# A change to a kernel

A Trainium2 kernel in Tile. Each change is traced through the code before it is run; then its result is given, and at the end why.

## The inputs

From the reference program:

~~~python
D_MODEL = 1024
BATCH = 1
SEQ = 256
DEPTH = 2
DEC_BATCH = 1
DEC_SEQ = 1024
PAST_LEN = 256
GRID_W = 64
POOL_WINDOWS = (2, 4, 8, 16)
N_POOL_GROUPS = len(POOL_WINDOWS)
POOL_WIDTH = D_MODEL // 4
POOL_GROUP = POOL_WIDTH // N_POOL_GROUPS
ATTN_WIDTH = D_MODEL // 2
N_HEADS = 4
V_DIM = ATTN_WIDTH // N_HEADS
QK_DIM = V_DIM // 2
Q_BLOCK = 128
ROPE_BASE = 10000.0
ROPE_AXIS_DIM = QK_DIM // 2
CHUNK = 128
SGU_WIDTH = D_MODEL // 4
SGU_GROUPS = 4
SGU_GROUP_DIM = SGU_WIDTH // SGU_GROUPS
QK_WIDTH = N_HEADS * 2 * QK_DIM
IN_WIDTH = POOL_WIDTH + 2 * QK_WIDTH + ATTN_WIDTH + 2 * SGU_WIDTH
MIX_WIDTH = POOL_WIDTH + ATTN_WIDTH + SGU_WIDTH
SPLITS = (POOL_WIDTH, POOL_WIDTH + QK_WIDTH, POOL_WIDTH + 2 * QK_WIDTH,
          POOL_WIDTH + 2 * QK_WIDTH + ATTN_WIDTH)
D_FF = -(-8 * D_MODEL // (3 * 256)) * 256
N_MOD = 6
EPS = 1e-6
kernel_name = "hybrid_pool_diffattn_sgu_prefix_dit_step"
~~~

The reference program's inputs, by name, type and shape:

~~~text
x_prompt: float32 [1, 256, 1024]
x_sample: float32 [1, 1024, 1024]
cache_k: float32 [1, 2, 256, 4, 128]
cache_v: float32 [1, 2, 256, 4, 128]
c: float32 [1, 1024]
c_ctx: float32 [1024]
norm1_g: float32 [2, 1024]
w_ada: float32 [2, 1024, 6144]
b_ada: float32 [2, 6144]
w_in: float32 [2, 1024, 2304]
w_pool: float32 [2, 4, 64, 64]
pool_scale: float32 [2, 256]
lam_q1: float32 [2, 64]
lam_k1: float32 [2, 64]
lam_q2: float32 [2, 64]
lam_k2: float32 [2, 64]
subln_g: float32 [2, 128]
sgu_norm_g: float32 [2, 256]
w_sgu: float32 [2, 4, 128, 128]
b_sgu: float32 [2, 4, 128]
w_out: float32 [2, 1024, 1024]
norm2_g: float32 [2, 1024]
w_ffn_in: float32 [2, 1024, 5632]
w_ffn_out: float32 [2, 2816, 1024]
final_g: float32 [1024]
~~~

## The kernel

This version passes the check below.

~~~python
import math
from contextlib import ExitStack
import numpy as np
import concourse.bass as bass
import concourse.bacc as bacc
import concourse.tile as tile
from concourse import mybir
from concourse.bass_utils import run_bass_kernel_spmd
F32 = mybir.dt.float32
F32R = mybir.dt.float32r
AF = mybir.ActivationFunctionType
ALU = mybir.AluOpType
AX = mybir.AxisListType
PSUM = bass.MemoryType.PSUM
DRAM = bass.MemoryType.DRAM
P = 128
D = 1024
KD = D // P
DEPTH = 2
SEQ = 256
DEC = 1024
T = SEQ + DEC
PAST = 256
NH = 4
DFF = 2816
NF = DFF // P
NKEY = PAST + DEC
GRID_W = 64
EPS = 1e-6
CH = ((0, 256), (256, 512), (768, 512))
COND = (0, 1, 1)
WINDOWS = (2, 4, 8, 16)
PADW = 8 + SEQ + 8 + DEC + 8
PADO = (8, 8 + SEQ + 8, 8 + SEQ + 8 + 512)
SWAP = [(i + 16) % 32 for i in range(32)]
C_N1, C_N2, C_NF = 0, 16, 32
C_ADA, C_PS, C_SUB, C_BS = 40, 136, 140, 142
C_IW, C_RT = 150, 152
NCOL = 152 + 2 * 16
def build(tc, d):
    nc = tc.nc
    V, S, G, PE = nc.vector, nc.scalar, nc.gpsimd, nc.tensor
    top = ExitStack()
    cp = top.enter_context(tc.tile_pool(name="cp", bufs=1))
    sm = top.enter_context(tc.tile_pool(name="sm", bufs=2))
    wp = top.enter_context(tc.tile_pool(name="wp", bufs=1))
    actp = top.enter_context(tc.tile_pool(name="actp", bufs=1))
    psb = top.enter_context(tc.tile_pool(name="psb", bufs=2, space=PSUM))
    dr = top.enter_context(tc.tile_pool(name="dr", bufs=1, space=DRAM))
    top.enter_context(tc.manual_schedule(engines={mybir.EngineType.PE}))
    uid = [0]
    def nm(s):
        uid[0] += 1
        return f"{s}_{uid[0]}"
    def opened(stack, name, **kw):
        return stack.enter_context(tc.tile_pool(name=nm(name), bufs=1, reuse_waits="tile", **kw))
    def psum(tag="b", pool=None):
        return (pool or psb).tile([P, 512], F32, tag=tag, name=nm("ps"))
    condr = cp.tile([P, KD, 2], F32, name="condr")
    nc.sync.dma_start(condr, d["condT"])
    cols = cp.tile([P, NCOL], F32, name="cols")
    nc.scalar.dma_start(cols, d["cols"])
    ident = cp.tile([P, P], F32, name="ident")
    nc.scalar.dma_start(ident, d["ident"])
    misc = cp.tile([P, 10], F32, name="misc")
    V.memset(misc[:, 0:2], 1.0 / D)
    V.memset(misc[:, 2:4], 1.0 / P)
    V.memset(misc[:, 4:5], EPS)
    V.memset(misc[:, 5:6], 0.0)
    ones_d, ones_e, epst, zerot = misc[:, 0:2], misc[:, 2:4], misc[:, 4:5], misc[:, 5:6]
    nlam = [misc[:, 6 + l:7 + l] for l in range(DEPTH)]
    subg = [misc[:, 8 + l:9 + l] for l in range(DEPTH)]
    mods = [cp.tile([P, 48, 2], F32, name=f"mod{l}") for l in range(DEPTH)]
    A1 = [cp.tile([P, KD, 2], F32, name=f"A1_{l}") for l in range(DEPTH)]
    A2 = [cp.tile([P, KD, 2], F32, name=f"A2_{l}") for l in range(DEPTH)]
    KS = [dr.tile([2, NH, P, SEQ + NKEY], F32R, name=f"KS{l}") for l in range(DEPTH)]
    QS = [dr.tile([2, NH, P, T], F32R, name=f"QS{l}") for l in range(DEPTH)]
    VS = [dr.tile([T, NH * P], F32, name=f"VS{l}") for l in range(DEPTH)]
    MS = [dr.tile([2, 4, P, T], F32R, name=f"MS{l}") for l in range(DEPTH)]
    XS = dr.tile([D, T], F32, name="XS")
    def ld(dst, src):
        nc.sync.dma_start(dst.bitcast(F32), src.bitcast(F32))
    def raw_slab(src):
        raw = wp.tile([P, 1024], F32, tag="raw", bufs=2, name=nm("raw"))
        nc.sync.dma_start(raw, src)
        return raw
    def split(hi, lo, src):
        S.copy(hi, src)
        V.tensor_sub(lo, src, hi.bitcast(F32))
    queue, ready = [], []
    def want(l):
        queue.extend(d["w_vuv"][l, 1, j] for j in range(4))
        queue.extend(d["w_in"][l, j] for j in range(2))
        queue.extend(d["w_vuv"][l, 0, j] for j in range(4))
        queue.extend(d["w_in"][l, 6 + h] for h in range(NH))
        queue.extend(d["w_in"][l, 2 + h] for h in range(NH))
        queue.extend(d["w_out"][l, m] for m in range(8))
        for f in range(NF + 1):
            if f < NF:
                queue.extend(d["w_fi"][l, f, i] for i in range(2))
            if f >= 2 and f % 2 == 0:
                queue.extend(d["w_fo"][l, (f - 2 + i) * P:(f - 1 + i) * P] for i in range(2))
    def fetch(n):
        while queue and len(ready) < n:
            raw = raw_slab(queue.pop(0))
            w = wp.tile([P, 2, 1024], F32R, tag="w", bufs=4, name=nm("w"))
            split(w[:, 0], w[:, 1], raw)
            ready.append(w)
    def load_w(n):
        fetch(4)
        return [ready.pop(0) for _ in range(n)]
    for l in range(DEPTH):
        want(l)
    def mm3(ps, ops):
        n = 3 * len(ops)
        i = 0
        for wh, wl, xh, xl in ops:
            for a, b in ((wl, xh), (wh, xl), (wh, xh)):
                PE.matmul(ps, lhsT=a, rhs=b, start=(i == 0), stop=(i == n - 1))
                i += 1
    def wslice(w, k):
        return w[:, 0, k * P:(k + 1) * P], w[:, 1, k * P:(k + 1) * P]
    def proj(ps, w, h):
        mm3(ps, [wslice(w, k) + (h[:, 0, k], h[:, 1, k]) for k in range(KD)])
    def act_tiles(nme, last=3):
        return [actp.tile([P, 2, KD, n], F32R, tag=f"act{c}", name=nm(nme))
                for c, (t0, n) in enumerate(CH[:last])]
    def rsqrt(r, t, v, eps, eps_col):
        S.activation(r, v, AF.Sqrt, bias=eps_col)
        V.reciprocal(r, r)
        V.scalar_tensor_tensor(t, in0=v, scalar=eps, in1=r, op0=ALU.add, op1=ALU.mult)
        V.scalar_tensor_tensor(t, in0=t, scalar=-0.5, in1=r, op0=ALU.mult, op1=ALU.mult)
        V.scalar_tensor_tensor(r, in0=t, scalar=1.5, in1=r, op0=ALU.add, op1=ALU.mult)
    def ada_first(pool):
        scond = pool.tile([P, KD, 32], F32, name="scond")
        V.memset(scond, 0.0)
        S.activation(scond[:, :, 0:2], condr, AF.Silu)
        ps = psum()
        for k in range(KD):
            for u in range(2):
                wt = pool.tile([P, 1024], F32, tag="adaw", bufs=5, name=nm("adaw"))
                nc.sync.dma_start(wt, d["w_ada0"][k * P:(k + 1) * P, u * 1024:(u + 1) * 1024])
                for i in range(2):
                    j = 2 * u + i
                    PE.matmul(ps[32 * j:32 * j + 32, :], lhsT=scond[:, k], rhs=wt[:, i * 512:(i + 1) * 512],
                              start=(k == 0), stop=(k == KD - 1), tile_position=(0, 32 * j))
        row = pool.tile([P, 512], F32, tag="nt", bufs=ntb[0], name=nm("adar"))
        S.copy(row, ps)
        pt = psb.tile([P, 4, 4, 32], F32, tag="b", name=nm("adat"))
        for t in range(4):
            PE.transpose(pt[:, t].rearrange("p a b -> p (a b)"), row[:, t * P:(t + 1) * P], ident)
        for q in range(2):
            V.tensor_add(mods[0][:, 0:16, q].rearrange("p (j t) -> p j t", t=4),
                         pt[:, :, :, q].rearrange("p t j -> p j t"),
                         cols[:, C_ADA:C_ADA + 16].rearrange("p (j t) -> p j t", t=4))
    def ada_cond(pool):
        condb = pool.tile([P, 2, D], F32, name=nm("condb"))
        nc.gpsimd.dma_start(condb, d["cond"].partition_broadcast(P))
        S.activation(condb, condb, AF.Silu)
        return condb
    def ada_row(l, j, condb):
        wt = raw_slab(d["w_adaT"][l, j])
        junk = psum()
        for q in range(2):
            acc = cols[:, C_ADA + l * 48 + j:C_ADA + l * 48 + j + 1]
            for u in range(2):
                o = mods[l][:, j, q:q + 1]
                V.tensor_tensor_reduce(
                    out=junk, in0=wt[:, u * 512:(u + 1) * 512], in1=condb[:, q, u * 512:(u + 1) * 512],
                    scale=1.0, scalar=acc, op0=ALU.mult, op1=ALU.add, accum_out=o)
                acc = o
    def gain(dst, l, col, g0):
        for q in range(2):
            V.scalar_tensor_tensor(
                dst[:, :, q], in0=mods[l][:, g0:g0 + KD, q], scalar=1.0,
                in1=cols[:, col:col + KD], op0=ALU.add, op1=ALU.mult)
    ntb = [2]
    class Norm:
        def __init__(self, tmp, acc, x, c):
            self.x, self.c, self.n = x, c, CH[c][1]
            self.acc, self.used = acc, set()
            self.tmp = lambda: tmp()[:, :self.n]
        def sq(self, k, eng):
            i = 0 if eng is G else 1
            if i not in self.used:
                self.used.add(i)
                S.activation(self.acc[i], self.x[:, k], AF.Square)
                return
            t = self.tmp()
            S.activation(t, self.x[:, k], AF.Square)
            eng.tensor_add(self.acc[i], self.acc[i], t)
        def sqs(self):
            for k in range(KD):
                self.sq(k, G if k in (0, 2, 5) else V)
        def stat(self):
            nt = self.n // P
            if len(self.used) == 2:
                V.tensor_add(self.acc[0], self.acc[0], self.acc[1])
            ps = psum()
            for i in range(nt):
                PE.transpose(ps[:, i * P:(i + 1) * P], self.acc[0][:, i * P:(i + 1) * P], ident)
            w = sm.tile([P, 3, 4], F32, tag="nst", name=nm("nst"))
            v, t = w[:, 0, :nt], w[:, 1, :nt]
            self.rs = w[:, 2, :nt]
            V.reduce_sum(t, ps[:, :self.n].rearrange("p (a b) -> p a b", b=P), axis=AX.X)
            V.tensor_scalar(v, t, 1.0 / D, EPS, op0=ALU.mult, op1=ALU.add)
            rsqrt(self.rs, t, v, 0.0, zerot)
        def rows(self):
            self.rb = psum()[:, :self.n]
            for i in range(self.n // P):
                PE.transpose(self.rb[:, i * P:(i + 1) * P], self.rs[:, i:i + 1].to_broadcast([P, P]), ident)
        def mod(self, h, l, Ag, sh0, ks=range(KD)):
            if ks[0] == 0:
                self.rows()
            q = COND[self.c]
            for k in ks:
                t = self.tmp()
                V.scalar_tensor_tensor(t, in0=self.x[:, k], scalar=Ag[l][:, k, q:q + 1], in1=self.rb,
                                       op0=ALU.mult, op1=ALU.mult)
                sh = mods[l][:, sh0 + k, q:q + 1]
                S.activation(h[:, 0, k], t, AF.Identity, bias=sh)
                V.scalar_tensor_tensor(h[:, 1, k], in0=t, scalar=sh, in1=h[:, 0, k].bitcast(F32),
                                       op0=ALU.add, op1=ALU.subtract)
    def norms(pool, xs, bufs=3):
        acc = pool.tile([P, 2, T], F32, tag="ft", bufs=bufs, name=nm("nacc"))
        def tmp():
            return pool.tile([P, 512], F32, tag="nt", bufs=ntb[0], name=nm("nt"))
        return [Norm(tmp, [acc[:, i, t0:t0 + n] for i in range(2)], xs[c], c) for c, (t0, n) in enumerate(CH)]
    def lam_setup(pool, l):
        lamv = pool.tile([P, 320], F32, tag="wsr", name=nm("lamv"))
        nc.gpsimd.dma_start(lamv[:, :256], d["lamv"][l].partition_broadcast(P))
        e = sm.tile([P, 2], F32, tag="le", name=nm("le"))
        for i in range(2):
            b = 2 * i * 64
            V.tensor_tensor_reduce(out=lamv[:, 256:], in0=lamv[:, b:b + 64], in1=lamv[:, b + 64:b + 128],
                                   scale=1.0, scalar=0.0, op0=ALU.mult, op1=ALU.add,
                                   accum_out=e[:, i:i + 1])
        S.activation(e, e, AF.Exp)
        li = 0.8 - 0.6 * math.exp(-0.3 * l)
        t = sm.tile([P, 1], F32, tag="lt", name=nm("lt"))
        V.tensor_sub(t, e[:, 0:1], e[:, 1:2])
        V.tensor_scalar(nlam[l], t, li, -1.0, op0=ALU.add, op1=ALU.mult)
        V.tensor_scalar_mul(subg[l], cols[:, C_SUB + l:C_SUB + l + 1], 1.0 - li)
    def scores(ps, kb, aq, m, q0, nkey, mid=None):
        for o in range(0, nkey, 512):
            if o == 1024 and mid:
                mid()
            n = min(512, nkey - o)
            for p in range(2):
                PE.matmul(ps[:, o:o + n], lhsT=aq[:, m, q0:q0 + P], rhs=kb[m][1 - p][:, o:o + n],
                          start=(p == 0), stop=(p == 1))
    def row_max(ps, st, m, nkey):
        V.reduce_max(st[:, m:m + 1], ps[:, :nkey], axis=AX.X, negate=True)
    def row_exp(E, ps, st, m, nkey):
        S.activation(E, ps[:, :nkey], AF.Exp, bias=st[:, m:m + 1], accum_out=st[:, 2 + m:3 + m])
    def combine(l, E, st):
        c = sm.tile([P, 2], F32, tag="ac", name=nm("ac"))
        V.reciprocal(c[:, 0:1], st[:, 3:4])
        V.scalar_tensor_tensor(c[:, 1:2], in0=st[:, 2:3], scalar=nlam[l], in1=c[:, 0:1],
                               op0=ALU.mult, op1=ALU.mult)
        V.scalar_tensor_tensor(E[0], in0=E[1], scalar=c[:, 1:2], in1=E[0], op0=ALU.mult, op1=ALU.add)
    def weigh(o, pt, vt, b, nb, nk):
        for i in range(nb):
            PE.matmul(o[:, :P], lhsT=pt[:, i * P:(i + 1) * P], rhs=vt(b + i),
                      start=(b + i == 0), stop=(b + i == nk - 1))
    def keep(pool, o, ps, ss):
        S.copy(o, ps[:, :P])
        j = pool.tile([P, P], F32, tag="oj", bufs=1, name=nm("oj"))
        S.activation(j, o, AF.Square, accum_out=ss)
    def out_scale(r, t, ss, s1):
        V.tensor_mul(t, s1, s1)
        V.tensor_scalar_mul(ss, ss, 1.0 / P)
        V.scalar_tensor_tensor(ss, in0=t, scalar=EPS, in1=ss, op0=ALU.mult, op1=ALU.add)
        rsqrt(r, t, ss, 0.0, zerot)
    def out_norm(l, o, r, hi, lo):
        ps = psum()
        for i in range(4):
            V.tensor_scalar_mul(o[:, i], o[:, i], r[:, i:i + 1])
            PE.transpose(ps[:, i * P:(i + 1) * P], o[:, i], ident)
        S.mul(hi, ps, subg[l])
        V.scalar_tensor_tensor(lo, in0=ps, scalar=subg[l], in1=hi.bitcast(F32), op0=ALU.mult, op1=ALU.subtract)
    def load_x(pools, src):
        out = []
        for c, (t0, n) in enumerate(CH):
            x = pools[c].tile([P, KD, n], F32, name=nm("x"))
            out.append((x, lambda x=x, t0=t0, n=n: nc.sync.dma_start(
                x, src[:, t0:t0 + n].rearrange("(k p) t -> p k t", p=P))))
        return [o[0] for o in out], [o[1] for o in out]
    xp = ExitStack()
    xpool = opened(xp, "xp")
    xs, go = load_x([xpool] * 3, d["xT"])
    go[1]()
    ns = norms(xpool, xs, 1)
    ns[1].sqs()
    hs = act_tiles("h1")
    ada_first(xpool)
    gain(A1[0], 0, C_N1, KD)
    ns[1].stat()
    ns[1].mod(hs[1], 0, A1, 0)
    uvw = load_w(4)
    go[0]()
    go[2]()
    ns[0].sqs()
    ns[2].sqs()
    hooks = {1: ns[0].stat, 2: lambda: ns[0].mod(hs[0], 0, A1, 0),
             4: ns[2].stat, 5: lambda: ns[2].mod(hs[2], 0, A1, 0)}
    for l in range(DEPTH):
        ab = ExitStack()
        ph = ExitStack()
        pas = ExitStack()
        pa = opened(pas, "pa", space=PSUM)
        def apsum():
            return pa.tile([P, 512], F32, tag="a", bufs=6, name=nm("pa"))
        def token_mm(w, c, i):
            ps = apsum()
            mm3(ps, [(hs[c][:, 0, k, i * P:(i + 1) * P], hs[c][:, 1, k, i * P:(i + 1) * P],
                      w[k // 2][:, 0, (k % 2) * 512:(k % 2 + 1) * 512],
                      w[k // 2][:, 1, (k % 2) * 512:(k % 2 + 1) * 512]) for k in range(KD)])
            return ps
        seq = (0, 1, 2) if l else (1, 0, 2)
        uv_order = [(c, i) for c in seq for i in range(CH[c][1] // P)]
        uv = {}
        for x in range(max(hooks) + 1):
            uv[uv_order[x]] = token_mm(uvw, *uv_order[x])
            if x in hooks:
                hooks[x]()
        xp.close()
        op = opened(ab, "op")
        ap = opened(ph, "ap")
        sub = ExitStack()
        gp = opened(sub, "gp")
        pp = opened(sub, "pp")
        cs = ExitStack()
        condb = ada_cond(opened(cs, "cb", side="right")) if l == 0 else None
        rows = list(range(2 * KD, 4 * KD)) if l == 0 else []
        def ada_some(n):
            for _ in range(min(n, len(rows))):
                ada_row(0, rows.pop(0), condb)
        sgg = gp.tile([P, 256], F32, name=nm("sgg"))
        nc.gpsimd.dma_start(sgg, d["sgu_g"][l].partition_broadcast(P))
        wsr = gp.tile([P, 4, P], F32, tag="wsr", name=nm("wsr"))
        nc.gpsimd.dma_start(wsr, d["w_sgu"][l])
        wsg = gp.tile([P, 2, 4, P], F32R, name=nm("wsg"))
        split(wsg[:, 0], wsg[:, 1], wsr)
        def stage(c, j, hl):
            t0, n = CH[c]
            for i in range(2):
                nc.gpsimd.dma_start(MS[l][i, j, :, t0:t0 + n], hl[:, i])
        gl, vn, vh = {}, {}, {}
        def uv_tile(c, i):
            if i == 0:
                gl[c] = gp.tile([P, 4, 512], F32, tag="gl", bufs=2, name=nm("gl"))
            ps = uv.pop((c, i)) if (c, i) in uv else token_mm(uvw, c, i)
            S.activation(gl[c][:, i], ps, AF.Gelu_apprx_tanh)
        def sgu_norm(c):
            nt = CH[c][1] // P
            g = gl[c]
            mv = sm.tile([P, 4, 2], F32, tag="smv", name=nm("smv"))
            for i in range(nt):
                bs = sm.tile([P, 6], F32, tag="sbs", name=nm("sbs"))
                V.bn_stats(bs, g[:, i, 256:512])
                V.bn_aggr(mv[:, i], bs)
            rs = sm.tile([P, 4], F32, tag="srs", name=nm("srs"))
            rt = sm.tile([P, 4], F32, tag="srt", name=nm("srt"))
            rsqrt(rs[:, :nt], rt[:, :nt], mv[:, :nt, 1], EPS, epst)
            vn[c] = gp.tile([P, 4, 256], F32, tag="vn", name=nm("vn"))
            for i in range(nt):
                V.tensor_scalar(vn[c][:, i], g[:, i, 256:512], mv[:, i, 0:1], rs[:, i:i + 1],
                                op0=ALU.subtract, op1=ALU.mult)
                G.tensor_mul(vn[c][:, i], vn[c][:, i], sgg)
            vh[c] = gp.tile([P, 2, 4, 256], F32R, tag="vh", name=nm("vh"))
            split(vh[c][:, 0, :nt], vh[c][:, 1, :nt], vn[c][:, :nt])
        def sgu_mix(c):
            nt = CH[c][1] // P
            for g in range(4):
                gs = slice(g * 64, (g + 1) * 64)
                ps = apsum().rearrange("p (a b) -> p a b", b=64)[:, :nt]
                mm3(ps, [(wsg[:, 0, g], wsg[:, 1, g], vh[c][:, 0, :nt, gs], vh[c][:, 1, :nt, gs])])
                V.scalar_tensor_tensor(vn[c][:, :nt, gs], in0=ps,
                                       scalar=cols[:, C_BS + l * 4 + g:C_BS + l * 4 + g + 1],
                                       in1=gl[c][:, :nt, gs], op0=ALU.add, op1=ALU.mult)
        def sgu_out(c):
            n = CH[c][1]
            for j in range(2):
                ps = apsum()
                for i in range(n // P):
                    PE.transpose(ps[:, i * P:(i + 1) * P], vn[c][:, i, j * P:(j + 1) * P], ident)
                ev = ap.tile([P, 2, 512], F32R, tag="ev", bufs=2, name=nm("ev"))[:, :, :n]
                split(ev[:, 0], ev[:, 1], ps[:, :n])
                stage(c, 2 + j, ev)
        px, psa, psb_ = {}, {}, {}
        def pool_proj(j, w, c):
            if c == 0:
                px[j] = pp.tile([P, PADW], F32, tag="xpd", name=nm("xpd"))
                G.memset(px[j], 0.0)
            ps = apsum()[:, :CH[c][1]]
            proj(ps, w, hs[c])
            S.copy(px[j][:, PADO[c]:PADO[c] + CH[c][1]], ps)
        halves = (slice(0, 64), slice(64, 128))
        def pool_sums(j):
            x = px[j]
            sa = psa[j] = pp.tile([P, PADW], F32, tag="sa", name=nm("sa"))
            sb = psb_[j] = pp.tile([P, PADW], F32, tag="sb", name=nm("sb"))
            V.tensor_add(sa[:, 1:PADW], x[:, 0:PADW - 1], x[:, 1:PADW])
            if j == 0:
                V.tensor_add(sb[64:, 2:PADW - 1], sa[64:, 1:PADW - 2], sa[64:, 3:PADW])
            else:
                V.tensor_add(sb[:, 2:PADW - 1], sa[:, 1:PADW - 2], sa[:, 3:PADW])
                V.tensor_add(sa[:, 4:PADW - 3], sb[:, 2:PADW - 5], sb[:, 6:PADW - 1])
                V.tensor_add(sb[64:, 8:PADW - 7], sa[64:, 4:PADW - 11], sa[64:, 12:PADW - 3])
            for half, s in zip(halves, (sa, sb)):
                rt = C_RT + j * 16
                for lo_, ln in ((PADO[0], SEQ), (PADO[1], DEC)):
                    V.tensor_mul(s[half, lo_:lo_ + 8], s[half, lo_:lo_ + 8], cols[half, rt:rt + 8])
                    V.tensor_mul(s[half, lo_ + ln - 8:lo_ + ln], s[half, lo_ + ln - 8:lo_ + ln],
                                 cols[half, rt + 8:rt + 16])
                V.scalar_tensor_tensor(s[half, 8:PADW - 8], in0=s[half, 8:PADW - 8],
                                       scalar=cols[half, C_IW + j:C_IW + j + 1],
                                       in1=x[half, 8:PADW - 8], op0=ALU.mult, op1=ALU.subtract)
        def pool_out(j, c):
            n = CH[c][1]
            scl = cols[:, C_PS + l * 2 + j:C_PS + l * 2 + j + 1]
            hl = ap.tile([P, 2, 512], F32R, tag="ev", bufs=2, name=nm("ph"))[:, :, :n]
            for half, s in zip(halves, (psa[j], psb_[j])):
                split(hl[half, 0], hl[half, 1], s[half, PADO[c]:PADO[c] + n])
            def fin():
                ps = apsum()[:, :n]
                mm3(ps, [(wpl[:, 0, j], wpl[:, 1, j], hl[:, 0], hl[:, 1])])
                ev = ap.tile([P, 2, 512], F32R, tag="ev", bufs=2, name=nm("ev"))[:, :, :n]
                S.mul(ev[:, 0], ps, scl)
                V.scalar_tensor_tensor(ev[:, 1], in0=ps, scalar=scl, in1=ev[:, 0].bitcast(F32),
                                       op0=ALU.mult, op1=ALU.subtract)
                stage(c, j, ev)
            return fin
        ca, cb, cc = seq
        n0 = len(uv)
        for x in range(n0):
            uv_tile(*uv_order[x])
        sgu_norm(ca)
        for x in range(n0, 10):
            uv_tile(*uv_order[x])
            if x == 6:
                lam_setup(gp, l)
                wpr = gp.tile([P, 2, P], F32, tag="wsr", name=nm("wpr"))
                nc.gpsimd.dma_start(wpr, d["w_pool"][l])
                wpl = gp.tile([P, 2, 2, P], F32R, name=nm("wpl"))
                split(wpl[:, 0], wpl[:, 1], wpr)
            ada_some(1)
            if x == 7:
                sgu_mix(ca)
            if x == 8:
                sgu_out(ca)
                sgu_norm(cb)
        w = load_w(1)[0]
        pool_proj(0, w, 0)
        pool_proj(0, w, 1)
        sgu_mix(cb)
        pool_proj(0, w, 2)
        sgu_out(cb)
        sgu_norm(cc)
        pool_sums(0)
        ada_some(1)
        w = load_w(1)[0]
        pool_proj(1, w, 0)
        pool_proj(1, w, 1)
        ada_some(1)
        sgu_mix(cc)
        for h in range(NH):
            ckr = gp.tile([P, PAST], F32, tag="wsr", name=nm("ckr"))
            nc.gpsimd.dma_start(ckr, d["ckT"][l, h])
            ckh = gp.tile([P, 2, PAST], F32R, tag="ckh", name=nm("ckh"))
            split(ckh[:, 0], ckh[:, 1], ckr)
            for i in range(2):
                nc.gpsimd.dma_start(KS[l][i, h, :, SEQ:SEQ + PAST], ckh[:, i])
        pool_proj(1, w, 2)
        sgu_out(cc)
        vw = load_w(4)
        nt_done = 0
        for c, (t0, n) in enumerate(CH):
            for i in range(n // P):
                ps = token_mm(vw, c, i)
                vt = ap.tile([P, 512], F32, tag="vt", bufs=2, name=nm("vt"))
                S.copy(vt, ps)
                nc.gpsimd.dma_start(VS[l][t0 + i * P:t0 + (i + 1) * P], vt)
                if c == 0:
                    nc.gpsimd.dma_start(d["nv"][l, i * P:(i + 1) * P], vt)
                if nt_done < 6:
                    if nt_done >= 1 and nt_done <= 3:
                        fin()
                    if nt_done < 3:
                        fin = pool_out(0, nt_done)
                    if nt_done == 3:
                        pool_sums(1)
                if nt_done >= 6:
                    if nt_done >= 7:
                        fin()
                    if nt_done < 9:
                        fin = pool_out(1, nt_done - 6)
                nt_done += 1
                ada_some(1)
        ada_some(len(rows))
        cs.close()
        sub.close()
        qp = opened(ph, "qp")
        kx = ExitStack()
        kp = opened(kx, "kp", side="right")
        cos = qp.tile([P, DEC], F32, name=nm("cos"))
        nc.sync.dma_start(cos, d["cos"])
        sin = qp.tile([P, DEC], F32, name=nm("sin"))
        nc.sync.dma_start(sin, d["sin"])
        def qk_evict(ps, h, c, isq):
            t0, n = CH[c]
            sc = 0.125 if isq else 1.0
            ev = ap.tile([P, 2, 512], F32R, tag="ev", bufs=2, name=nm("ev"))[:, :, :n]
            if c == 0:
                if not isq:
                    kr = ap.tile([P, 512], F32, tag="vt", bufs=2, name=nm("kr"))[:, :n]
                    S.copy(kr, ps)
                    nc.gpsimd.dma_start(d["nk"][l, h], kr)
                src = ps
            else:
                o = t0 - SEQ
                src = qp.tile([P, 512], F32, tag="qc", bufs=2, name=nm("qc"))
                V.tensor_mul(src, ps, cos[:, o:o + n])
                sh = qp.tile([P, 512], F32, tag="qs", bufs=2, name=nm("qs"))
                V.stream_shuffle(sh, ps, mask=SWAP)
                V.tensor_mul(sh, sh, sin[:, o:o + n])
                V.tensor_add(src, src, sh)
            S.mul(ev[:, 0], src, sc)
            V.scalar_tensor_tensor(ev[:, 1], in0=src, scalar=sc, in1=ev[:, 0].bitcast(F32),
                                   op0=ALU.mult, op1=ALU.subtract)
            for i in range(2):
                if isq:
                    nc.gpsimd.dma_start(QS[l][i, h, :, t0:t0 + n], ev[:, i])
                else:
                    k0 = 0 if c == 0 else PAST + t0
                    nc.gpsimd.dma_start(KS[l][i, h, :, k0:k0 + n], ev[:, i])
        def load_kb(pool, h, k0, n, tag, bufs):
            kb = []
            for m in range(2):
                row = []
                for i in range(2):
                    t = pool.tile([P, n], F32R, tag=tag, bufs=bufs, name=nm("kb"))
                    for r in range(2):
                        ld(t[r * 64:(r + 1) * 64], KS[l][i, h, m * 64:(m + 1) * 64, k0:k0 + n])
                    row.append(t)
                kb.append(row)
            return kb
        def load_q(h, t0):
            aq = kp.tile([P, 2, 256], F32R, tag="aq", bufs=2, name=nm("aq"))
            for m in range(2):
                for i in range(2):
                    ld(aq[i * 64:(i + 1) * 64, m], QS[l][i, h, m * 64:(m + 1) * 64, t0:t0 + 256])
            return aq
        cx = ExitStack()
        cxp = opened(cx, "cx")
        o_ctx = op.tile([P, 8, P], F32, tag="o", name=nm("o"))
        st_ctx = op.tile([P, 8, 4], F32, tag="st", name=nm("st"))
        var = op.tile([P, 2, NH, 8], F32, tag="var", name=nm("var"))
        rinv = op.tile([P, 2, NH, 8], F32, tag="rinv", name=nm("rinv"))
        vtmp = op.tile([P, 2, NH, 8], F32, tag="vtmp", name=nm("vtmp"))
        def ctx_scores(h):
            kb = load_kb(cxp, h, 0, SEQ, "kbp", 8)
            aq = load_q(h, 0)
            vp = cxp.tile([P, 2, P], F32, tag="vp", bufs=2, name=nm("vp"))
            nc.sync.dma_start(vp, VS[l][0:SEQ, h * P:(h + 1) * P].rearrange("(a p) e -> p a e", p=P))
            Es = []
            for i in range(2):
                Et = cxp.tile([P, 2, SEQ], F32, tag="E", bufs=3, name=nm("E"))
                E = [Et[:, m] for m in range(2)]
                sp = apsum()
                st = st_ctx[:, 2 * h + i]
                for m in range(2):
                    scores(sp[:, m * SEQ:], kb, aq, m, i * P, SEQ)
                for m in range(2):
                    row_max(sp[:, m * SEQ:], st, m, SEQ)
                    row_exp(E[m], sp[:, m * SEQ:], st, m, SEQ)
                combine(l, E, st)
                Es.append(E)
            return Es, vp
        def ctx_pv(h, Es, vp):
            for i in range(2):
                tp = psum()
                for x in range(2):
                    PE.transpose(tp[:, x * P:(x + 1) * P], Es[i][0][:, x * P:(x + 1) * P], ident)
                pt = cxp.tile([P, SEQ], F32, tag="pt", bufs=2, name=nm("pt"))
                S.copy(pt, tp[:, :SEQ])
                o = psum()
                weigh(o, pt, lambda a: vp[:, a], 0, 2, 2)
                keep(cxp, o_ctx[:, 2 * h + i], o, var[:, 0, 0, 2 * h + i:2 * h + i + 1])
        mix = [None] * 3
        def mix_tile(c):
            mix[c] = actp.tile([P, 2, KD, CH[c][1]], F32R, tag=f"act{c}", name=nm("mix"))
        def ctx_out(b):
            dst = [mix[0][:, i, 2 + 2 * b:4 + 2 * b].rearrange("p k n -> p (k n)") for i in range(2)]
            out_norm(l, o_ctx[:, b * 4:b * 4 + 4], rinv[:, 0, 0, b * 4:b * 4 + 4], *dst)
        def qk_step(ws, isq, c, h, ps):
            ps = ps[:, :CH[c][1]]
            proj(ps, ws[h], hs[c])
            if c == 2:
                fetch(h + 1)
            qk_evict(ps, h, c, isq)
        ws = load_w(4)
        for c in range(3):
            for h in range(NH):
                qk_step(ws, False, c, h, apsum())
        ws = load_w(4)
        for h in range(NH):
            qk_step(ws, True, 0, h, apsum())
        for h in range(NH):
            qk_step(ws, True, 1, h, apsum())
            if h:
                ctx_pv(h - 1, *pend)
            pend = ctx_scores(h)
        qk_step(ws, True, 2, 0, apsum())
        ctx_pv(NH - 1, *pend)
        qk_step(ws, True, 2, 1, apsum())
        mix_tile(0)
        out_scale(rinv[:, 0, 0], vtmp[:, 0, 0], var[:, 0, 0], st_ctx[:, :, 2])
        cx.close()
        pas.close()
        ph2 = ExitStack()
        ep = opened(kx, "ep", side="right")
        sps = opened(kx, "sps", space=PSUM)
        boxes = {}
        def open_rest():
            ph.close()
            boxes["bo"] = opened(ab, "bo")
            boxes["bp"] = opened(ph2, "bp")
            mix_tile(1)
            mix_tile(2)
        o_all = []
        stt = op.tile([P, NH, 8, 4], F32, tag="stt", name=nm("stt"))
        man = ExitStack()
        man.enter_context(tc.manual_schedule())
        tiles = {}
        def piece(j, stg):
            if j not in tiles:
                return
            T_ = tiles[j]
            vg = lambda a: T_["box"]["vt"][a // 5][:, a % 5]
            i, st = T_["i"], T_["st"][:, T_["i"]]
            if stg[0] == "t":
                b = int(stg[1])
                T_["tp", b] = psum()
                for x in range(min(4, 10 - 4 * b)):
                    PE.transpose(T_["tp", b][:, x * P:(x + 1) * P],
                                 T_["E"][0][:, (4 * b + x) * P:(4 * b + x + 1) * P], ident)
            elif stg[0] == "c" and stg != "comb":
                b = int(stg[1])
                n = min(4, 10 - 4 * b) * P
                T_["pt", b] = boxes["bp"].tile([P, 512], F32, tag="pt", bufs=3, name=nm("pt"))
                S.copy(T_["pt", b][:, :n], T_["tp", b][:, :n])
            elif stg[0] == "v":
                b = int(stg[1])
                if b == 0:
                    T_["po"] = psum()
                weigh(T_["po"], T_["pt", b], vg, 4 * b, min(4, 10 - 4 * b), 10)
            elif stg == "out":
                keep(boxes["bp"], T_["box"]["o"][:, i], T_["po"], var[:, 1, T_["h"], i:i + 1])
                del tiles[j]
            elif stg[0] == "s":
                m = int(stg[1])
                T_["S", m] = sps.tile([P, 1536], F32, tag=stg, bufs=1, name=nm("S"))
                scores(T_["S", m], T_["kb"], T_["aq"], m, (i % 2) * P, NKEY,
                       (lambda: piece(j - 2, "t1")) if m == 1 and (j < 8 or j % 8) else None)
            elif stg[0] == "m":
                row_max(T_["S", int(stg[1])], st, int(stg[1]), NKEY)
            elif stg[0] == "e":
                m = int(stg[1])
                T_["E"].append(ep.tile([P, NKEY], F32, tag=f"E{m}", bufs=3 - 2 * m, name=nm("E")))
                row_exp(T_["E"][m], T_["S", m], st, m, NKEY)
            elif stg == "comb":
                combine(l, T_["E"], st)
        NQ = 8 * NH
        mix_ld = [(c, y) for c in range(3) for y in range(4)]
        for j in range(NQ + 3):
            if j < NQ:
                h, i = divmod(j, 8)
                if i == 0:
                    aq = load_q(h, SEQ)
                    kb = load_kb(kp, h, SEQ, NKEY, "kb", 5)
                    box = {}
                elif i % 2 == 0:
                    aq = aq_next
                if i % 2 and i < 7:
                    aq_next = load_q(h, SEQ + (i + 1) * P)
                if (j and i == 0) or j == 2:
                    if j == 2:
                        open_rest()
                    bp = boxes["bp"]
                    vt = box["vt"] = [bp.tile([P, 5, P], F32, tag="vt", bufs=3, name=nm("vt")) for _ in range(2)]
                    hc = slice(h * P, (h + 1) * P)
                    for x, n, src in ((0, 2, d["cv"][l, :, hc]), (2, 3, VS[l][SEQ:SEQ + 3 * P, hc]),
                                      (5, 5, VS[l][SEQ + 3 * P:, hc])):
                        nc.gpsimd.dma_start(vt[x // 5][:, x % 5:x % 5 + n],
                                            src.rearrange("(a p) e -> p a e", p=P))
                    box["o"] = boxes["bo"].tile([P, 8, P], F32, tag="o", bufs=NH - 1, name=nm("o")) \
                        if h < NH - 1 else op.tile([P, 8, P], F32, tag="o", name=nm("o"))
                    o_all.append(box["o"])
                if j > 2 and mix_ld:
                    c, y = mix_ld.pop(0)
                    t0, n = CH[c]
                    for x in range(2):
                        nc.gpsimd.dma_start(mix[c][:, x, (0, 1, 6, 7)[y]].bitcast(F32),
                                            MS[l].bitcast(F32)[x, y, :, t0:t0 + n])
                tiles[j] = dict(h=h, i=i, kb=kb, aq=aq, box=box, st=stt[:, h], E=[])
            new = j < NQ and j % 8 == 0 and j > 0
            piece(j, "s0")
            piece(j, "m0")
            piece(j - 1, "e1")
            piece(j - 3, "v2")
            piece(j - 3, "out")
            piece(j - 2, "t0")
            piece(j - 2, "c0")
            piece(j - 1, "comb")
            if new or j >= NQ:
                piece(j - 2, "t1")
                piece(j - 2, "c1")
                piece(j, "e0")
                piece(j - 2, "v0")
                piece(j, "s1")
                piece(j, "m1")
            else:
                piece(j, "s1")
                piece(j - 2, "c1")
                piece(j, "e0")
                piece(j, "m1")
                piece(j - 2, "v0")
            piece(j - 2, "t2")
            piece(j - 2, "c2")
            piece(j - 2, "v1")
            if j < 2:
                qk_step(ws, True, 2, 2 + j, psum())
                ctx_out(j)
        man.close()
        ph2.close()
        kx.close()
        xp = ExitStack()
        fs = ExitStack()
        fps = opened(fs, "fps", space=PSUM)
        xs, go = load_x([opened(xp, f"x{c}", side="right") for c in range(3)], d["xT"] if l == 0 else XS)
        for g in go:
            g()
        def fpsum(n):
            return fps.tile([P, 512], F32, tag="f", bufs=6, name=nm("f"))[:, :n]
        def add_x(c, m, ps, g0):
            V.scalar_tensor_tensor(xs[c][:, m], in0=ps, scalar=mods[l][:, g0 + m, COND[c]:COND[c] + 1],
                                   in1=xs[c][:, m], op0=ALU.mult, op1=ALU.add)
        def w_out(c, m, w):
            ps = fpsum(CH[c][1])
            proj(ps, w, mix[c])
            add_x(c, m, ps, 2 * KD)
        out_scale(rinv[:, 1], vtmp[:, 1], var[:, 1], stt[:, :, :, 2])
        def mix_out(c, h):
            b = c - 1
            out_norm(l, o_all[h][:, b * 4:b * 4 + 4], rinv[:, 1, h, b * 4:b * 4 + 4],
                     mix[c][:, 0, 2 + h], mix[c][:, 1, 2 + h])
        ws = load_w(4)
        for m in range(4):
            w_out(0, m, ws[m])
            mix_out(1 + m // 2, 2 * (m % 2))
            mix_out(1 + m // 2, 2 * (m % 2) + 1)
        ab.close()
        fp = opened(xp, "fp")
        ntb[0] = 5 if l else 3
        rows2 = []
        if l == 0:
            condb = ada_cond(opened(xp, "cb", side="right"))
            rows2 = [(0, j) for j in range(4 * KD, 6 * KD)] + [(1, j) for j in range(6 * KD)]
        def ada_next(n):
            for _ in range(min(n, len(rows2))):
                ada_row(*rows2.pop(0), condb)
        for c in (1, 2):
            for m in range(4):
                w_out(c, m, ws[m])
                if c == 2:
                    fetch(m + 1)
                ada_next(1)
        ws = load_w(4)
        ns = norms(fp, xs)
        h2 = act_tiles("h2")
        for c in range(3):
            for m in range(4):
                w_out(c, 4 + m, ws[m])
                if c == 2:
                    fetch(m + 1)
                if c == 0:
                    ns[c].sq(m, G)
                    if m == 3:
                        ns[c].sq(4, G)
                else:
                    ns[c].sq(2 * m, G)
                    ns[c].sq(2 * m + 1, V)
                    if c == 1 and m == 0:
                        for k in range(5, KD):
                            ns[0].sq(k, V)
                        if l == 0:
                            gain(A2[0], 0, C_N2, 4 * KD)
                    if m == 1:
                        ns[c - 1].stat()
                    if m == 2:
                        ns[c - 1].mod(h2[c - 1], l, A2, 3 * KD)
        def ft_tile():
            return fp.tile([P, 2, T], F32R, tag="ft", bufs=3, name=nm("ft"))
        def gate_up(w, ft, c):
            t0, n = CH[c]
            pg = fpsum(n)
            proj(pg, w[0], h2[c])
            pu = fpsum(n)
            proj(pu, w[1], h2[c])
            sg = fp.tile([P, 512], F32, tag="nt", bufs=ntb[0], name=nm("sg"))[:, :n]
            S.activation(sg, pg, AF.Silu)
            V.tensor_mul(sg, sg, pu)
            split(ft[:, 0, t0:t0 + n], ft[:, 1, t0:t0 + n], sg)
            ada_next(1)
        def ffn_in():
            w, ft = load_w(2), ft_tile()
            for c in range(3):
                gate_up(w, ft, c)
            return ft
        def ffn_out(f0, fts):
            ws = load_w(2)
            last = f0 == NF - 2
            seq = (0, 1, 2) if l + 1 < DEPTH else (1, 2, 0)
            order = [(c, m) for c in seq for m in range(KD)] if last else \
                    [(c, m) for m in range(KD) for c in range(3)]
            if last:
                nn = norms(fp, xs)
                hn = act_tiles("h1", 2) if l + 1 < DEPTH else None
                room = actp.tile([P, 16, 512], F32, tag="act2", name=nm("room"))
                turn = [0]
                def tmp():
                    turn[0] += 1
                    return room[:, turn[0] % 16]
                for x in range(2 if l + 1 < DEPTH else 3):
                    nn[x].tmp = lambda n=nn[x]: tmp()[:, :n.n]
            for c, m in order:
                t0, n = CH[c]
                ps = fpsum(n)
                mm3(ps, [wslice(ws[i], m) + (fts[i][:, 0, t0:t0 + n], fts[i][:, 1, t0:t0 + n])
                         for i in range(2)])
                add_x(c, m, ps, 5 * KD)
                if last:
                    nn[c].sq(m, V if m >= 6 else G)
                    if c != seq[0]:
                        pn = nn[seq[seq.index(c) - 1]]
                        if m == 2:
                            pn.stat()
                        if m >= 4:
                            pre = {0: 2, 1: 1}.get(pn.c, 2)
                            finish(pn, hn, range((m - 4) * pre, (m - 3) * pre))
            return (nn, hn) if last else None
        def finish(n, hn, ks, l=l, fp=fp):
            t0, w = CH[n.c]
            if l + 1 < DEPTH:
                if ks[0] == 0:
                    nc.sync.dma_start(XS[:, t0:t0 + w].rearrange("(k p) t -> p k t", p=P), n.x)
                    if n.c == 2:
                        hn.append(actp.tile([P, 2, KD, w], F32R, tag="act2", name=nm("h1")))
                n.mod(hn[n.c], l + 1, A1, 0, ks)
                return
            if ks[0] == 0:
                n.rows()
            for k in ks:
                t = n.x[:, k]
                V.scalar_tensor_tensor(t, in0=t, scalar=cols[:, C_NF + k:C_NF + k + 1], in1=n.rb,
                                       op0=ALU.mult, op1=ALU.mult)
                nc.sync.dma_start(d["yT"][k * P:(k + 1) * P, t0:t0 + w], t)
        ws = load_w(4)
        fts = [ft_tile(), ft_tile()]
        for c in range(3):
            for i in range(2):
                gate_up(ws[2 * i:2 * i + 2], fts[i], c)
                if (c, i) == (0, 1):
                    ns[2].stat()
                if (c, i) == (1, 0):
                    ns[2].mod(h2[2], l, A2, 3 * KD)
        for f in range(2, NF, 2):
            nxt = ffn_in()
            ffn_out(f - 2, fts)
            fts = [nxt, ffn_in()]
        if l + 1 < DEPTH:
            ada_next(len(rows2))
            gain(A1[l + 1], l + 1, C_N1 + 8, KD)
            gain(A2[l + 1], l + 1, C_N2 + 8, 4 * KD)
        nn, hn = ffn_out(NF - 2, fts)
        fs.close()
        if l + 1 < DEPTH:
            hs = hn
            uvw = load_w(4)
            finish(nn[1], hn, range(4, KD))
            hooks = {1: nn[2].stat, 2: lambda f=finish, n=nn[2], h=hn: f(n, h, range(KD))}
        else:
            finish(nn[1], hn, range(4, KD))
            nn[0].stat()
            finish(nn[0], None, range(KD))
            xp.close()
    top.close()
def rope_tables():
    n_rows = DEC // GRID_W
    rows = np.repeat(np.arange(n_rows), GRID_W).astype(np.float32)
    colsv = np.tile(np.arange(GRID_W), n_rows).astype(np.float32)
    inv = (1.0 / (10000.0 ** (np.arange(0, 32, 2, dtype=np.float32) / 32))).astype(np.float32)
    cos = np.zeros((P, DEC), np.float32)
    sin = np.zeros((P, DEC), np.float32)
    for p in range(P):
        r = p % 64
        pos = rows if r < 32 else colsv
        a = (pos * inv[r % 16]).astype(np.float32)
        cos[p] = np.cos(a)
        sin[p] = np.sin(a) * (-1.0 if (r % 32) < 16 else 1.0)
    return cos, sin
def pool_consts():
    iw = np.zeros((P, 2), np.float32)
    rt = np.zeros((P, 2, 16), np.float32)
    t = np.arange(SEQ)
    for g, w in enumerate(WINDOWS):
        cnt = np.clip(t + w - w // 2, 0, SEQ) - np.clip(t - w // 2, 0, SEQ)
        j, o = g // 2, (g % 2) * 64
        iw[o:o + 64, j] = 1.0 / w
        rt[o:o + 64, j, :8] = w / cnt[:8]
        rt[o:o + 64, j, 8:] = w / cnt[-8:]
    return iw, rt
def host_inputs(i):
    a = {k: np.asarray(v) for k, v in i.items()}
    f = lambda v: np.ascontiguousarray(v, dtype=np.float32)
    o = {}
    o["xT"] = f(np.concatenate([a["x_prompt"][0], a["x_sample"][0]], 0).T)
    o["cond"] = f(np.stack([a["c_ctx"], a["c"][0]], 0))
    o["condT"] = f(np.stack([a["c_ctx"], a["c"][0]], 1).reshape(KD, P, 2).transpose(1, 0, 2))
    o["w_ada0"] = f(a["w_ada"][0][:, :2048])
    o["w_adaT"] = f(a["w_ada"].transpose(0, 2, 1).reshape(DEPTH, 48, P, D))
    def kt(w):
        w = w.reshape(DEPTH, KD, P, -1, P)
        return f(w.transpose(0, 3, 2, 1, 4).reshape(DEPTH, -1, P, D))
    wi = a["w_in"]
    o["w_in"] = kt(np.concatenate([wi[:, :, :1280]], 2))
    vuv = wi[:, :, 1280:2304].reshape(DEPTH, 4, 2, P, 2, 512)
    o["w_vuv"] = f(vuv.transpose(0, 4, 1, 3, 2, 5).reshape(DEPTH, 2, 4, P, D))
    o["w_out"] = kt(a["w_out"])
    fi = a["w_ffn_in"].reshape(DEPTH, KD, P, 2, NF, P)
    o["w_fi"] = f(fi.transpose(0, 4, 3, 2, 1, 5).reshape(DEPTH, NF, 2, P, D))
    o["w_fo"] = f(a["w_ffn_out"])
    wpl = np.zeros((DEPTH, P, 2, P), np.float32)
    for g in range(4):
        s = (g % 2) * 64
        wpl[:, s:s + 64, g // 2, s:s + 64] = a["w_pool"][:, g]
    o["w_pool"] = wpl
    o["w_sgu"] = f(a["w_sgu"].transpose(0, 3, 1, 2))
    o["sgu_g"] = f(a["sgu_norm_g"])
    o["ckT"] = f(a["cache_k"][0].transpose(0, 2, 3, 1))
    o["cv"] = f(a["cache_v"][0].reshape(DEPTH, PAST, NH * P))
    o["lamv"] = f(np.stack([a["lam_q1"], a["lam_k1"], a["lam_q2"], a["lam_k2"]], 1).reshape(DEPTH, -1))
    cols = np.zeros((P, NCOL), np.float32)
    pc = lambda v, n: v.reshape(n, P).T
    for l in range(DEPTH):
        cols[:, C_N1 + 8 * l:C_N1 + 8 * l + 8] = pc(a["norm1_g"][l], 8)
        cols[:, C_N2 + 8 * l:C_N2 + 8 * l + 8] = pc(a["norm2_g"][l], 8)
        cols[:, C_ADA + 48 * l:C_ADA + 48 * l + 48] = pc(a["b_ada"][l], 48)
        cols[:, C_PS + 2 * l:C_PS + 2 * l + 2] = pc(a["pool_scale"][l], 2)
        cols[:, C_SUB + l] = a["subln_g"][l]
        cols[:, C_BS + 4 * l:C_BS + 4 * l + 4] = a["b_sgu"][l].T
    cols[:, C_NF:C_NF + 8] = pc(a["final_g"], 8)
    iw, rt = pool_consts()
    cols[:, C_IW:C_IW + 2] = iw
    cols[:, C_RT:C_RT + 32] = rt.reshape(P, 32)
    o["cols"] = cols
    o["ident"] = np.eye(P, dtype=np.float32)
    o["cos"], o["sin"] = rope_tables()
    return o
OUTS = {"yT": (D, T), "nk": (DEPTH, NH, P, SEQ), "nv": (DEPTH, SEQ, NH * P)}
def kernel(**inputs):
    arrays = host_inputs(inputs)
    nc = bacc.Bacc("TRN2", target_bir_lowering=False, num_devices=1)
    d = {}
    for k, v in arrays.items():
        d[k] = nc.dram_tensor(k, v.shape, F32, kind="ExternalInput").ap()
    for k, s in OUTS.items():
        d[k] = nc.dram_tensor(k, s, F32, kind="ExternalOutput").ap()
    with tile.TileContext(nc) as tc:
        build(tc, d)
    nc.finalize()
    r = run_bass_kernel_spmd(nc, [arrays], core_ids=[0]).results[0]
    y = np.asarray(r["yT"]).T
    nk = np.asarray(r["nk"]).transpose(0, 3, 1, 2)[None]
    nv = np.asarray(r["nv"]).reshape(1, DEPTH, SEQ, NH, P)
    return (np.ascontiguousarray(y[None, :SEQ]), np.ascontiguousarray(y[None, SEQ:]),
            np.ascontiguousarray(nk), np.ascontiguousarray(nv))
~~~

## The check

Each version is built for the chip and then run in the instruction-level simulator with its race detector on. The run must end, and the outputs must be finite and agree with the reference within bounds. A version can fail by a data race, a semaphore race, a deadlock, NaN or inf, wrong values, a read of memory that it has not written, or a refusal by the build. The simulator fills memory that was never written with NaN and refuses most reads of bytes that still belong to an earlier tile. Tile gives a tile its slot at its first write; tiles of one tag take their slots in the order in which the code first writes them, while other ready work may be reordered; a deadlock over slots is found when the kernel is built.

## Change 1, to the kernel above

~~~diff
--- before.py
+++ after.py
@@ -845,11 +845,14 @@
                     nn[c].sq(m, V if m >= 6 else G)
                     if c != seq[0]:
                         pn = nn[seq[seq.index(c) - 1]]
-                        if m == 2:
+                        if m == 3:
                             pn.stat()
-                        if m >= 4:
-                            pre = {0: 2, 1: 1}.get(pn.c, 2)
-                            finish(pn, hn, range((m - 4) * pre, (m - 3) * pre))
+                        if m >= 5:
+                            pre = 1 if l + 1 < DEPTH and pn.c else 3
+                            finish(pn, hn, range((m - 5) * pre, min(KD, (m - 4) * pre)))
+                    elif m == 0:
+                        warm = sm.tile([P, 1], F32, tag="lt", name=nm("warm"))
+                        S.activation(warm, nn[c].acc[0][:, 0:1], AF.Sqrt)
             return (nn, hn) if last else None
         def finish(n, hn, ks, l=l, fp=fp):
             t0, w = CH[n.c]
@@ -889,10 +892,9 @@
         if l + 1 < DEPTH:
             hs = hn
             uvw = load_w(4)
-            finish(nn[1], hn, range(4, KD))
+            finish(nn[1], hn, range(3, KD))
             hooks = {1: nn[2].stat, 2: lambda f=finish, n=nn[2], h=hn: f(n, h, range(KD))}
         else:
-            finish(nn[1], hn, range(4, KD))
             nn[0].stat()
             finish(nn[0], None, range(KD))
             xp.close()
~~~

### Trace

1. The diff, hunk by hunk.
 - Hunk 1a: inside `if last`, `pn.stat()` moves from `m == 2` to `m == 3`. It touches `psb` tag "b", `sm` tag "nst" and `acc`.
 - Hunk 1b: `finish` now starts at `m >= 5`, with `pre` 1 or 3 and an upper end capped at KD.
 - Hunk 1c: a new `elif m == 0` branch takes a [128,1] tile of `sm` tag "lt" and writes it by a Sqrt ACTIVATE from `nn[c].acc[0][:, 0:1]`.
 - Hunk 2a: for l = 0 the trailing call becomes `finish(nn[1], hn, range(3, KD))`.
 - Hunk 2b: for l = 1 the trailing `finish(nn[1], hn, range(4, KD))` is removed.

2. Do the slices still cover k = 0..7 once each at l = 0? There `seq = (0, 1, 2)`.
 - At c = 1, `pn = nn[0]` and `pn.c` is 0, so `pre = 3`. m = 5 gives range(0,3), m = 6 gives range(3,6), and m = 7 gives range(6, min(8,9)) = range(6,8). That is eight slices, none empty, so `ks[0]` is always defined.
 - At c = 2, `pn = nn[1]` and `pre = 1`. m = 5, 6, 7 give k = 0, 1, 2. The trailing call covers 3..7, which completes the set.
 - `nn[2]` is still finished by hook 2 with range(KD).

3. The same count at l = 1, where `seq = (1, 2, 0)` and `l + 1 < DEPTH` is false, so `pre = 3` for every `pn`.
 - At c = 2, `nn[1]` gets 0..2, 3..5, 6..7.
 - At c = 0, `nn[2]` gets the same.
 - `nn[0]` is done by `finish(nn[0], None, range(KD))`.
 The removed call would have scaled slices 4..7 of `nn[1].x` a second time, because `finish` multiplies `t = n.x[:, k]` in place. Its removal matches the new coverage, and every `yT` row block is stored once.

4. Is the input of `stat` complete at m = 3 of the next chunk? `nn[c].sq(m, ...)` runs for m = 0..7 of chunk `pn.c` before c changes, since `order` for `last` is c-major. Both accumulators are in `used` (G for m < 6, V for m = 6 and 7). `stat` adds `acc[1]` into `acc[0]`, transposes, reduces and writes `self.rs`. The call runs once per chunk, so the add is not repeated.

5. Is `rs` there before `rows`? `rows` is called when `ks[0] == 0`, at m = 5, and `stat` was written at m = 3. `rs` lives in "nst" with two buffers. The next "nst" tile comes from the next chunk's `stat`, after this chunk's `rows` has read `rs`. Nothing evicts it.

6. PSUM tag "b" has two slots. Trip at l = 0, c = 2: `stat` takes one slot at m = 3, and `reduce_sum` is its last reader. `rows` takes the other at m = 5 and holds `rb` through k = 0, 1, 2 and the trailing call for k = 3..7.
 - The matmuls between use `fpsum` from `fps`, a different pool.
 - Hook 1, `nn[2].stat`, needs one "b" slot, and the earlier stat slot is free. Hook 2's `rows` then takes the slot of `nn[1].rb`, whose last readers are Vector instructions written before it. They wait on no later PE work.
 - At l = 1, `rb` of `nn[1]` now ends at m = 7 of c = 2, before `stat` of `nn[2]` at m = 3 of c = 0. The holding time is shorter than before the change. No slot cycle arises with PE in code order.

7. Can the pending PE transposes block the matmuls for good? The m = 5 matmuls and their `add_x` are written before `rows`. The transposes wait for `rs`, which needs only Vector and Scalar work from `stat` and its PE transposes at m = 3. Everything `rows` waits on is earlier in the code, so there is no circular wait.

8. The scratch `room` has 16 slices of 512 columns, taken as `room[:, turn[0] % 16]`. Regrouping only changes which slice a temporary gets. With three slices of `mod` in one call, the reuse distance is still 16 temporaries, and an overwrite of a slice in use is a dependency inside one tile, which Tile tracks. The "act2" handover: the last writer and reader of `room` is `finish(nn[1], hn, range(3, KD))`. It is written before hook 2, where the new "act2" tile of `hn` is first written. The order of first writes is kept.

9. Stored `x` at l = 0: the XS store runs at `ks[0] == 0`, now at m = 5. `add_x` for chunk `pn.c` ended with m = 7 of that chunk, so the residual is final, and `mod` only reads `x`. At l = 1 the in-place scaling of `n.x` begins after all `sq` reads of that chunk, and `rb` depends on `acc` rather than on `x`, so the overwritten slices do not feed the norm.

10. The new ACTIVATE: which bytes does it read, and who wrote them? It runs at c = `seq[0]`, m = 0, after `nn[c].sq(m, V if m >= 6 else G)`. With m = 0 the engine is G, so `i = 0`. The set `used` is empty, and `S.activation(self.acc[i], self.x[:, k], AF.Square)` writes all n columns of `acc[0]`. Column 0 is therefore written, for chunk 0 at l = 0 and chunk 1 at l = 1. The value is a square, so Sqrt sees a non-negative finite number and gives no NaN.

11. Could that read race? The producer is the Square just ahead on the same engine. The vector page's stale read of a ScalarE accumulator output shows that same-engine order alone is not enough there, but here Tile records the tile dependency and emits the wait. The next write to `acc[0]` is `eng.tensor_add` on G for m = 1, a write after this read, also tracked.

12. Is the operand legal? `acc[0]` is the slice `acc[:, i, t0:t0 + n]`, so `[:, 0:1]` is [128,1] fp32 in SBUF, and so is the output. Bias is the default, as in the Square and Silu calls. For the table, the Trainium skill page on ScalarE says the back end places a load before each activation that needs one, so an extra Sqrt among Square and Copy costs at most a table switch.

13. Tag "lt" has two buffers of [128,1]. `lam_setup` writes `t` once per layer and reads it at once. `warm` has no reader, so it is released after its writer. At most four tiles rotate through the tag, and each is releasable before the next needs a slot. The shape equals the existing one, so space does not grow.

14. `elif m == 0` pairs with `if c != seq[0]`, so the warm-up runs only in the first chunk, and `sm` and `nm` are in scope. `finish` is called from `ffn_out` after its definition, with `l` bound by default.

15. Weighing: slice coverage is exact in both layers, and the removed call goes with the full coverage at l = 1. The riskiest new access is the read of `nn[c].acc[0][:, 0:1]`. It is closed by `S.activation(self.acc[i], self.x[:, k], AF.Square)`, which runs first with `i = 0`. The forecast is that the version passes.

Verdict before the run: it passes the check (chance of passing: 96 in 100).

### Result

The version passed the check.

## Why change 1 passed

A near version produced NaN or inf:

~~~text
output 0 (1, 256, 1024): relative error 2.908e-06 (under 2e-2 is asked for); farthest at (0, 204, 194): -8.23259449005127 for -8.232685089111328
output 1 (1, 1024, 1024): relative error nan (under 2e-2 is asked for); farthest at (0, 0, 384): nan for 2.495941162109375; 327680 of 1048576 elements are not finite
output 2 (1, 2, 256, 4, 128): relative error 1.562e-06 (under 2e-2 is asked for); farthest at (0, 1, 213, 2, 51): -1.7614641189575195 for -1.7615039348602295
output 3 (1, 2, 256, 4, 128): relative error 1.566e-06 (under 2e-2 is asked for); farthest at (0, 1, 42, 0, 5): -3.5018882751464844 for -3.5019326210021973
~~~

From that version to this one:

~~~diff
--- before.py
+++ after.py
@@ -849,5 +849,5 @@
                             pn.stat()
                         if m >= 5:
-                            pre = 3 if pn.c == 0 else 1
+                            pre = 1 if l + 1 < DEPTH and pn.c else 3
                             finish(pn, hn, range((m - 5) * pre, min(KD, (m - 4) * pre)))
                     elif m == 0:
@@ -896,5 +896,4 @@
             hooks = {1: nn[2].stat, 2: lambda f=finish, n=nn[2], h=hn: f(n, h, range(KD))}
         else:
-            finish(nn[2], hn, range(3, KD))
             nn[0].stat()
             finish(nn[0], None, range(KD))
~~~

The easiest place to break this change is the coverage of k in layer l = 1. There `finish` scales `n.x[:, k]` in place and stores the only copy of that `yT` block, so each k must come exactly once for each chunk.

The line that keeps it right is `pre = 1 if l + 1 < DEPTH and pn.c else 3`. At l = 1 it gives 3 for every `pn`, so m = 5, 6, 7 cover 0..2, 3..5 and 6..7 of `nn[1]`, and then of `nn[2]`. `nn[0]` gets `range(KD)` after the loop. At l = 0, `nn[1]` gets 0, 1, 2 in the loop and `range(3, KD)` afterwards.

The near version had `pre = 3 if pn.c == 0 else 1`. At l = 1 both `nn[1]` and `nn[2]` got only k = 0..2, and its trailing `finish(nn[2], hn, range(3, KD))` completed `nn[2]` alone. Slices 3..7 of `nn[1]` were never stored: 5 × 128 features × 512 tokens = 327680, the message's count. The first bad element, (0, 0, 384), is feature 3 × 128 at the first sample token. Output 0, fed by chunk 0, stayed good.

The rule comes from the code together with the stated NaN fill of unwritten memory.

The trace in hindsight. The forecast was right. Step 3 decided it: at l = 1 it counted 0..2, 3..5, 6..7 for `nn[1]` and `nn[2]` and matched the removed trailing call to that coverage. Step 2 did the same for l = 0. The pass settles, for the simulator, the doubts of steps 6 to 8 over the "b" slots and the "act2" handover, and those of steps 10 to 13 over the Sqrt into `warm`. Steps 11 and 12 rested partly on Tile's tracking and the back end's table loads, which the printed kernel lines do not show. Behaviour on a chip is not run.

To carry over. When work on slices is regrouped between a loop and trailing calls, list the slices each chunk gets in each layer, and check that loop and trailing call name the same chunk and together cover every slice once.
